# A change to a kernel

A Trainium2 kernel in raw Bass. Each change is traced through the code before it is run; then its result is given, and at the end why.

## The inputs

From the reference program:

~~~python
D_MODEL = 1024
BATCH = 1
SEQ = 256
DEPTH = 2
MEM_LEN = 256
GROUP_WIDTH = D_MODEL // 2
D_MIX = 3 * GROUP_WIDTH
MOBA_HEAD_DIM = 64
MOBA_HEADS = GROUP_WIDTH // MOBA_HEAD_DIM
MOBA_BLOCK = 256
MOBA_TOPK = 3
MOBA_Q_CHUNK = 16
HGRN_HEAD_DIM = 128
HGRN_HEADS = GROUP_WIDTH // HGRN_HEAD_DIM
HGRN_CHUNK = 64
MEM_HEAD_DIM = 128
MEM_HEADS = GROUP_WIDTH // MEM_HEAD_DIM
ROPE_THETA = 500000.0
ROPE_DIM = MOBA_HEAD_DIM // 4
NORM_EPS = 1e-6
IN_COLS = 3 * GROUP_WIDTH + 3 * GROUP_WIDTH + GROUP_WIDTH + D_MIX
CHUNK = 64
RMS_EPS = 1e-6
DN_HEADS = 4
DN_DK = 128
DN_DV = 128
DN_CONV = 4
DN_QKV = 2 * DN_HEADS * DN_DK + DN_HEADS * DN_DV
DN_VAL = DN_HEADS * DN_DV
RET_HEADS = 4
RET_DK = 128
RET_DV = 128
RET_QK = RET_HEADS * RET_DK
RET_VAL = RET_HEADS * RET_DV
ROPE_BASE = 10000.0
GN_EPS = 1e-5
POOL_WINDOWS = (2, 4, 8, 16)
POOL_GROUPS = 4
POOL_GROUP = 128
POOL_WIDTH = POOL_GROUPS * POOL_GROUP
N_BRANCH = 3
D_FF = -(-8 * D_MODEL // (3 * 256)) * 256
def setup_inputs(seed=0):
    out = dict(first_inputs(seed))
    for name, value in second_inputs(seed + 1).items():
        if name != "x":
            out[name + "_2"] = value
    return out
def setup_inputs(seed=0):
    import zlib
    import numpy as np
    out = dict(_drawn_inputs(seed))
    spreads = {}
    factors = {'moba_q_norm': 8.0,
     'moba_k_norm': 8.0,
     'hgrn_o_norm': 3.495,
     'mem_norm_g': 8.0,
     'mem_q_norm': 8.0,
     'mem_k_norm': 8.0,
     'hgrn_lb_logits': 3.122,
     'dn_out_norm_2': 3.759,
     'ret_out_norm_2': 3.28}
    for name, (base, spread) in spreads.items():
        noise = np.random.default_rng([zlib.crc32(name.encode()), seed]).standard_normal(out[name].shape)
        drawn = base * np.exp(spread * noise) if base else spread * noise
        out[name] = __import__('jax').numpy.asarray(drawn.astype(out[name].dtype))
    for name, factor in factors.items():
        out[name] = (out[name] * factor).astype(out[name].dtype)
    return out
~~~

## The kernel

This version passes the check below. Parts that the changes do not touch are left out, as marked.

~~~python
import numpy as np
import concourse.bass as bass
from concourse import mybir
from contextlib import ExitStack
P = 128
S = 256
TT = S // P
D = 1024
KD = D // P
DEPTH = 2
G = D // 2
MEM = 256
# ... lines 13 to 20 left out
SLOTS = 4
# ... lines 22 to 113 left out
GROUPS_2 = [("RQ", KD), ("RK", KD), ("Q", KD), ("K", KD), ("V", KD), ("RV", KD), ("PU", KD), ("RG", KD), ("DZ", KD)] \
    + [(f"G{j}", KD) for j in (2, 3, 4, 5, 0)] + [(f"BP{j}", NH) for j in range(2)] + [(f"BR{j}", NH) for j in range(2)] \
    + [("G1", KD)] + [(f"BD{j}", NH) for j in range(2)] \
    + [("M0", KD), ("M1", KD)] + [(f"F{j}", KD) for j in range(FF_G)] + [("E0", KF), ("E1", KF)]
GROUPS = [(f"A{l}.{g}", k) for l in range(DEPTH) for g, k in GROUPS_1] + [(f"B{l}.{g}", k) for l in range(DEPTH) for g, k in GROUPS_2]
GROUP_NO = {g: n for n, (g, _) in enumerate(GROUPS)}
# ... lines 120 to 123 left out
COL_2.update({f"G{j}": 4616 + 512 * j for j in range(6)})
BA_COL = 2048
def weight_units():
    out = []
    for g, (_, k) in enumerate(GROUPS):
# ... lines 129 to 135 left out
UNITS = weight_units()
SPLIT_MIX = {f"B{l}.{g}" for l in range(DEPTH) for g in COL_2}
SPLIT_A = {f"A{l}.{g}" for l in range(DEPTH) for g, _ in GROUPS_1}
BRANCHES = {f"B{l}.B{b}{j}" for l in range(DEPTH) for b in "PRD" for j in range(2)}
RING_MIX = SPLIT_MIX | BRANCHES
SPLIT = SPLIT_A | RING_MIX | {f"B{l}.{g}" for l in range(DEPTH) for g in ["M0", "M1"] + [f"F{j}" for j in range(FF_G)] + ["E0", "E1"]}
MIX_HI = 2
MIX_UNITS = {l: [u for u, (g, _, _) in enumerate(UNITS) if GROUPS[g][0] in RING_MIX and GROUPS[g][0][1] == str(l)] for l in range(DEPTH)}
AHEAD = 2
PART_K = 2
PARTS = [(u, k, min(PART_K, nk - k)) for u, (g, _, nk) in enumerate(UNITS) if GROUPS[g][0] in SPLIT for k in range(0, nk, PART_K)]
def halves_until(u):
    return sum(-(-nk // PART_K) for _, _, nk in UNITS[:u + 1])
def parts_until(u):
    return sum(1 for v, _, _ in PARTS if v <= u)
# ... lines 151 to 154 left out
def last_unit(group):
    return max(u for u, (g, _, _) in enumerate(UNITS) if g == GROUP_NO[group])
def first_unit(group):
    return min(u for u, (g, _, _) in enumerate(UNITS) if g == GROUP_NO[group])
def mixer_program(nc, w, out):
    F = mybir.dt.float32
# ... lines 161 to 165 left out
    with ctx:
        def sb(name, shape, dt=F):
            return ctx.enter_context(nc.sbuf_tensor(name, shape, dt))
        def sem(name):
            return ctx.enter_context(nc.semaphore(name))
        wt = sb("wt", [P, SLOTS, UNIT_K, F32_COLS])
        wt_byte = nc.sbuf_base - 4 * SLOTS * UNIT_K * F32_COLS
# ... lines 173 to 175 left out
        x = sb("x", [P, TT, D])
# ... lines 177 to 204 left out
        def region(at, *shape):
            n = int(np.prod(shape))
            assert at + n <= ARENA
            v = arena[:, at:at + n]
            if len(shape) == 1:
                return v
            names = "abcd"[:len(shape)]
            return v.rearrange(f"p ({' '.join(names)}) -> p {' '.join(names)}",
                               **{c: s for c, s in zip(names[:-1], shape[:-1])})
        R1 = {g: 1024 * n for n, g in enumerate(["QH", "FH", "IH", "QA", "KA", "VA", "QM", "Z0", "Z1", "Z2", "KM", "VM"])}
# ... lines 215 to 222 left out
        a_QT, a_KT, a_S, a_PT, a_o, a_hi = take(2048), take(1024), take(3072), take(3072), take(1024), take(2048)
        assert at <= ARENA, at
        mem_hat = region(a_memh, TT, KD, P)
        mem_s = region(a_memT, TT, KD, P)
        dtmp, etmp = region(a_memT, NH, S), region(a_memT + 1024, NH, S)
        qs, ks, cum = region(a_qs, NH, S), region(a_ks, NH, S), region(a_B, NH, S)
        qmul = [region(a_qm + 512 * i, NH, P) for i in range(2)]
        kmul = [region(a_km + 512 * i, NH, P) for i in range(2)]
        ks_back = region(a_km + 1024, NH, P)
        flips, both_st = region(a_lo, 2 * P), region(a_lo + 2 * P, NH, P)
# ... lines 233 to 238 stand in the diff
        xs = region(a_S, TT, D)
        sq = region(R1["KA"], 2048)
        o_tmp = region(a_o, TT, G)
        km_sq, qm_sq, z_sig = region(R1["Z0"], 8, P), region(a_S, 8, P), region(R1["KM"], TT, G)
        qk_sq = region(R1["Z0"], 2048)
        names_2 = ["Q", "K", "V", "DZ", "RQ", "RK", "RV", "RG", "PU", "G0", "G1", "G2", "G3", "G4", "G5"]
# ... lines 245 to 267 left out
        g_mp, g_fp = region(b_e + 2048, D), region(b_gf, D)
        pw = region(b_pw, 4, P)
        late_turns = region(b_turn, 4 * P)
        def turn(n):
            v = early_turns[:, (n - 1) * P:n * P] if n < 3 else late_turns[:, (n - 3) * P:(n - 2) * P]
            return v[:, None, :].to_broadcast([P, NH, P])
        xs2 = region(b_e, TT, D)
# ... lines 275 to 279 left out
        wt_rest = nc.alloc_sbuf_tensor_at("wt_rest", [P, SLOTS, UNIT_K, F32_COLS], FR, offset=wt_byte)
        wt_hi = [part(f"wt_hi{i}", [b_x + 2048, b_c + 1024, b_ml, b_kt][i], UNIT_K, F32_COLS) for i in range(SLOTS)]
# ... lines 282 to 288 left out
        mem_hi, mem_rest = part("mem_hi", a_PT, TT, KD, P), part("mem_rest", a_memT, TT, KD, P)
# ... lines 290 to 297 left out
        mres = region(R2["Q"], TT, D)
# ... lines 299 to 301 left out
        sum_hi = [part(f"sum_hi{j}", R2[f"G{4 + j}"], TT, 4, P) for j in range(2)]
        sum_rest = [part(f"sum_rest{j}", R2[f"G{2 + j}"], TT, 4, P) for j in range(2)]
        def reg(blk, g):
            return region((R1 if blk == "A" else R2)[g], TT, F32_COLS)
        def heads(v, n=NH):
            return v.rearrange("p t (h d) -> p (t h) d", h=n)
        gp = ctx.enter_context(nc.psum_tensor("gp", [P, 4, F32_COLS], F))
# ... lines 309 to 314 stand in the diff
        step_read = [sem(f"step_read{i}") for i in range(4)]
        pow_asked, pow_given = sem("pow_asked"), sem("pow_given")
        v_chain, a_chain = sem("v_chain"), sem("a_chain")
        out_done = sem("out_done")
        w_rounded, w_split = sem("w_rounded"), sem("w_split")
        named = {}
        pow_widths = []
        def sig(name):
            if name not in named:
                named[name] = sem(name)
            return named[name]
        def computed(step):
            return step_done, STEP_NO[step] + 1
        def read_out(step):
            return step_read[STEP_NO[step] % 4], STEP_NO[step] // 4 + 1
        def bank(step, *dims):
            v = mp[:, STEP_NO[step] % 4]
            if len(dims) == 2:
                n = dims[0] * dims[1]
                return v[:, 0:n].rearrange("p (a b) -> p a b", a=dims[0])
            return v[:, 0:dims[0]] if dims else v
        def group_bank(group, t):
            return gp[:, 2 * (GROUP_NO[group] % 2) + t]
        def summed(group):
            return w_used, halves_until(last_unit(group))
        def part_used(u, k):
            return w_used, halves_until(u - 1) + k // PART_K + 1
        def taken(group):
            return group_read[GROUP_NO[group] % 2], GROUP_NO[group] // 2 + 1
        def mixer_index(u):
            name = GROUPS[UNITS[u][0]][0]
            return MIX_UNITS[int(name[1])].index(u) if name in RING_MIX else None
        def first_index(u):
            return u - first_unit(f"A{GROUPS[UNITS[u][0]][0][1]}.KM")
        def rounded_part(u):
            if u == last_unit(f"A{DEPTH - 1}.O1"):
                return final_hi
            if GROUPS[UNITS[u][0]][0] in SPLIT_A:
                return out_hi[u % 2] if first_index(u) in (24, 25, 28, 29) else first_hi[u % 2]
            i = mixer_index(u)
            if i is None:
                return wt_hi[u % SLOTS]
            return wt_hi[i] if MIX_HI <= i < 2 * MIX_HI else mix_hi[i % MIX_HI]
        def rows_of(group, k, t):
            n = group[3:]
            if group in SPLIT_A and n in ("KM", "VM"):
                return mem_hi[:, t, k, :], mem_rest[:, t, k, :]
# ... lines 362 to 375 left out
            if n[0] == "F":
# ... lines 377 to 382 left out
        def group_banks(group):
            b = 2 * (GROUP_NO[group] % 2)
            return gp[:, b:b + 2, :]
# ... lines 386 to 389 left out
        def col(name, l):
            r0, k = COL_A[name]
            return cols[:, r0 + l * k:r0 + (l + 1) * k]
        def next_units(name):
            return [first_unit(name) + i for i in range(SLOTS)]
# ... lines 395 to 397 left out
        def unit_loads(u):
            g, k0, nk = UNITS[u]
            name = GROUPS[g][0]
            l, n = int(name[1]), name[3:]
            def piece(src, c0, width=F32_COLS, to=0):
                return (wt[:, u % SLOTS, 0:nk, to:to + width],
                        src[l, k0 * P:(k0 + nk) * P, c0:c0 + width].rearrange("(k p) n -> p k n", p=P))
            if name[0] == "A":
                if n in ("KM", "VM"):
                    return [piece(w["w_mem_kv"], 0 if n == "KM" else G)]
                if n[0] == "O":
                    return [piece(w["w_out"], G * int(n[1]))]
                return [piece(w["w_in"], COL_1[n])]
            if n in COL_2:
                return [piece(w["w_in_2"], COL_2[n])]
            j = int(n[-1]) if n[0] != "F" else int(n[1:])
            if n[0] == "B":
                return [piece(w[{"P": "w_branch_pool_2", "R": "w_branch_ret_2", "D": "w_branch_dn_2"}[n[1]]], G * j)]
            if n[0] == "M":
                return [piece(w["w_out_2"], G * j)]
            if n[0] == "F":
                return [piece(w["ffn_gate_2"], 256 * j, 256), piece(w["ffn_up_2"], 256 * j, 256, 256)]
            return [piece(w["ffn_down_2"], G * j)]
        slot_total = [0] * SLOTS
        unit_value = []
        for u in range(len(UNITS)):
            slot_total[u % SLOTS] += 16 * len(unit_loads(u))
            unit_value.append(slot_total[u % SLOTS])
# ... lines 426 to 434 stand in the diff
                                      ("lb", "hgrn_lb_logits"), ("pool_scale", "pool_scale_2")):
                        r0, k = COL_A[name]
                        sp.dma_start(small[r0:r0 + DEPTH * k, 0:P], w[src].rearrange("l (k p) -> (l k) p", p=P)).then_inc(loaded["rows"], 16)
                    sp.dma_start(small[0:TAP_ROWS, P:2 * P], w["dn_conv_2"].rearrange("l w (k p) -> (l w k) p", p=P)).then_inc(loaded["rows_b"], 16)
                    for name, src in (("ret_g", "ret_out_norm_2"), ("do_g", "dn_out_norm_2"), ("mq_g", "mem_q_norm"), ("mk_g", "mem_k_norm"),
                                      ("ho_g", "hgrn_o_norm")):
                        r0, k = COL_B[name]
                        sp.dma_start(small[r0:r0 + DEPTH * k, P:2 * P], w[src].rearrange("l (k p) -> (l k) p", p=P)).then_inc(loaded["rows_b"], 16)
                if u == SLOTS:
                    for c0, c1 in ((P, CONST_AT["cos"][0]), (CONST_AT["ret_decay"][0], CONST_AT["inv_freq"][0])):
                        sp.dma_start(const[:, c0:c1], w["shape_constants"][:, c0:c1]).then_inc(loaded["const"], 16)
                    c0 = LATER_AT["lower"][0]
                    sp.dma_start(flips, w["shape_constants"][:, c0:c0 + 2 * P]).then_inc(loaded["flips"], 16)
                    sp.dma_start(pos[:, :], w["positions"][0].rearrange("(t p) -> p t", p=P), allow_slow_non_contiguous=True).then_inc(loaded["gain1"], 16)
                    sp.dma_start(C("inv_freq"), w["shape_constants"][:, CONST_AT["inv_freq"][0]:CONST_COLS]).then_inc(loaded["gain1"], 16)
                    for l in range(DEPTH):
                        for dst, src in ((g_qk[:, l, 0], "moba_q_norm"), (g_qk[:, l, 1], "moba_k_norm"), (a_log[:, l], "dn_A_log_2"),
                                         (dt_bias[:, l], "dn_dt_bias_2")):
                            sp.dma_start(dst, w[src][l:l + 1].to_broadcast([P, dst.shape[1]])).then_inc(loaded["gain1"], 16)
                        sp.dma_start(w_ba[:, l], w["w_in_2"][l, :, BA_COL:BA_COL + 8].rearrange("(k p) n -> p k n", p=P)).then_inc(loaded["ba"], 16)
                if u >= SLOTS:
                    sp.wait_ge(w_used, halves_until(u - SLOTS))
                if u == last_unit(f"A{DEPTH - 1}.O1") + SLOTS:
                    c0 = LATER_AT["lower"][0]
                    sp.dma_start(lower, w["shape_constants"][:, c0:c0 + P]).then_inc(loaded["lower"], 16)
                if u == last_unit(f"A{DEPTH - 1}.O1") + 2 * SLOTS + 1:
                    c0 = LATER_AT["turn"][0]
                    for dst, c1 in ((early_turns, c0), (late_turns, c0 + 2 * P)):
                        sp.dma_start(dst, w["shape_constants"][:, c1:c1 + dst.shape[1]]).then_inc(loaded["masks"], 16)
                if u == last_unit(f"A{DEPTH - 1}.O1") + 2 * SLOTS:
                    c0, c1 = CONST_AT["cos"][0], CONST_AT["ret_decay"][0]
                    sp.dma_start(const[:, c0:c1], w["shape_constants"][:, c0:c1]).then_inc(loaded["const2"], 16)
                for dst, src in unit_loads(u):
                    sp.dma_start(dst, src).then_inc(w_loaded[u % SLOTS], 16)
            for t in range(TT):
                sp.wait_ge(sig("x_tile"), 2 * (3 * DEPTH) - TT + t + 1)
                sp.dma_start(out[0, t * P:(t + 1) * P, :], x[:, t, :]).then_inc(out_done, 16)
            sp.wait_ge(out_done, 16 * TT)
        @block.tensor
        def _(pe):
# ... lines 475 to 490 left out
            def split_part(n, t_range, tile_ready=None):
                u, k1, nk = PARTS[n]
                g, k0, _ = UNITS[u]
                group = GROUPS[g][0]
                hi, rest = rounded_part(u), wt_rest[:, u % SLOTS]
# ... lines 496 to 506 left out
                else:
                    for t in t_range:
                        if tile_ready is not None:
                            pe.wait_ge(*tile_ready(t))
# ... lines 511 to 517 left out
            def split_units(group, count, halfway=None, tile_ready=None):
                for _ in range(count):
                    u = state["unit"]
                    g, k0, _ = UNITS[u]
                    assert GROUPS[g][0] == group
                    state["unit"] += 1
                    if k0 == k_ends(group)[0] and g >= 2:
                        pe.wait_ge(group_read[g % 2], g // 2)
                    for n in range(parts_until(u - 1), parts_until(u)):
                        if halfway is not None and n > parts_until(u - 1):
                            halfway()
                        split_part(n, range(TT), tile_ready).then_inc(w_used, 1)
            def split_tail(count, between={}, signal=True, banks_of=None):
                first = state["unit"]
                state["unit"] += count
                for t in range(TT):
                    for u in range(first, first + count):
                        g, k0, _ = UNITS[u]
# ... lines 536 to 559 left out
            def rows_first(prefix, n):
                tile_taken(prefix, 0)
                def banks_of(g):
                    if n == DEPTH:
                        return sig("x_tile"), 2 * (n - 1) + 1
                    return sig("tile0_read"), 2 * (n - DEPTH - 1) + 1 + g - GROUP_NO[GROUPS[UNITS[state["unit"] - SLOTS][0]][0]]
                split_tail(SLOTS, {(0, 3): lambda: tile_transposes(prefix, n, 1), (1, 0): lambda: tile_taken(prefix, 1)}, signal=False, banks_of=banks_of)
            def x_transposes(names, src, n):
                for i in range(4):
# ... lines 569 to 581 stand in the diff
                begin("colB", (loaded["rows_b"], 16 * (1 + len(COL_B))))
# ... lines 583 to 593 stand in the diff
                split_units(s("FH"), 2)
                for t in range(TT):
                    transposes(s(f"kmT{t}"), [reg("A", "KM")[:, t, P * j:P * j + P] for j in range(4)], (sig("km_normed"), l + 1))
                for g in ("QH", "IH"):
                    split_units(s(g), 2)
                def hg_quad(step, keys, queries):
                    for h in range(NH):
# ... lines 601 to 610 left out
                def flip_values():
                    begin(s("ihr"), (loaded["flips"], 16))
# ... lines 613 to 619 left out
                km3 = reg("A", "KM").rearrange("p t (h m) -> p t h m", h=NH)
# ... lines 621 to 682 left out
                for src, n in (("QA", "qaT"), ("KA", "kaT")):
                    for t in range(TT):
                        transposes(s(f"{n}{t}"), [reg("A", src)[:, t, P * j:P * j + P] for j in range(4)], (sig("qk_rotated"), l + 1))
# ... lines 686 to 712 left out
            for l in range(DEPTH):
# ... lines 714 to 802 left out
                def pool_mix():
                    for i in range(2):
                        begin(s(f"py{i}"), read_out(s(f"pm{i}")), (loaded["early"], 16 * (l + 1)))
# ... lines 806 to 860 left out
                def sum_transposes(j):
                    for t in range(TT):
                        transposes(s(f"yT{2 * j + t}"), [reg("B", f"G{2 + j}")[:, t, P * q:P * q + P] for q in range(4)],
# ... lines 864 to 872 left out
                split_tail(SLOTS, {(0, 1): lambda: sum_transposes(1), (0, 2): lambda: sums_taken(1),
                                   (1, 2, "halfway"): lambda: tile_transposes(s("fT"), DEPTH + 2 * l + 1, 0)})
                rows_first(s("fT"), DEPTH + 2 * l + 1)
                def hid_transposes(j):
                    transposes(s(f"fh{j}"), [sg[:, j % 2, t, P * c:P * c + P] for c in range(2) for t in range(TT)], group_in(f"F{j}"))
# ... lines 878 to 881 left out
                for j in range(3, FF_G):
                    split_units(s(f"F{j}"), 1)
                    hid_transposes(j - 1)
                    split_units(s(f"F{j}"), 1)
# ... lines 886 to 891 left out
                split_units(s("E1"), -(-KF // UNIT_K) - SLOTS)
                split_tail(SLOTS, {(1, 2, "halfway"): lambda: tile_transposes(f"B{l + 1}.xT", DEPTH + 2 * l + 2, 0)} if l + 1 < DEPTH else {})
            assert state["unit"] == len(UNITS) and state["step"] == len(STEPS)
        @block.scalar
        def _(act):
# ... lines 897 to 901 left out
            def move(name, func=ACT.Copy, dst=None):
                act.wait_ge(*summed(name))
                dst = reg(name[0], name[3:]) if dst is None else dst
                nc.scalar.activation(dst, group_banks(name), func).then_inc(group_read[GROUP_NO[name] % 2], 1)
            def move_memory(name):
                act.wait_ge(*summed(name))
                for t in range(TT):
                    ins = nc.scalar.activation(reg("A", name[3:])[:, t], group_bank(name, t), ACT.Copy, scale=small[:, 504 + t:505 + t])
                ins.then_inc(group_read[GROUP_NO[name] % 2], 1)
            rounded = [0]
# ... lines 912 to 918 stand in the diff
                    elif GROUPS[UNITS[u][0]][0] in SPLIT_A:
                        n = first_index(u)
                        if n in (24, 25):
                            act.wait_ge(*computed(f"A{GROUPS[UNITS[u][0]][0][1]}.hg8"))
                        elif n > 25 or (u > n and n < 2):
                            act.wait_ge(*part_used(u - 4, k))
                        elif u >= 2:
                            act.wait_ge(*part_used(u - 2, k))
                    elif i is not None and i >= MIX_HI:
                        mixer = MIX_UNITS[int(GROUPS[UNITS[u][0]][0][1])]
                        if i < 2 * MIX_HI:
                            act.wait_ge(w_used, halves_until(mixer[0] - 1))
                        else:
                            act.wait_ge(*part_used(mixer[i - 2 * MIX_HI if i < 3 * MIX_HI else i - MIX_HI], k))
                    nc.scalar.activation(rounded_part(u)[:, k:k + nk, :], wt[:, u % SLOTS, k:k + nk, :], ACT.Copy)\
                        .then_inc(w_rounded, 1)
                    rounded[0] += 1
            def x_square(n, t, junk):
                if n > 0:
                    act.wait_ge(sig("x_tile"), 2 * (n - 1) + t + 1)
# ... lines 939 to 948 stand in the diff
                ins = nc.scalar.activation(region(R1["Z0"], TT, D)[:, t], region(a_S, TT, D)[:, t], ACT.Square, accum_out=small[:, 364 + t:365 + t])
            ins.then_inc(sig("mem_squared"), 1)
            for l in range(DEPTH):
                s = lambda n: f"A{l}.{n}"
                def round_until(i):
                    round_weights(parts_until(first_unit(s("KM")) + i))
                def evacuate(step, dst, src, scale=1.0):
                    act.wait_ge(*computed(s(step)))
                    nc.scalar.activation(dst, src, ACT.Copy, scale=scale).then_inc(step_read[STEP_NO[s(step)] % 4], 1)
                def y_rounded(j):
                    for t in range(TT):
                        act.wait_ge(*computed(s(f"yT{2 * j + t}")))
                        scale = 1.0 if j != 1 else col_b("ho_g", l)
                        nc.scalar.activation(gated_hi[j][:, t], bank(s(f"yT{2 * j + t}"), 4, P), ACT.Copy, scale=scale).then_inc(sig("y_rounded"), 1)
                def gate_sigmoid(j):
                    act.wait_ge(*taken(s(f"Z{j}")))
                    if j == 2:
                        act.wait_ge(*computed(s("ms3")))
# ... lines 967 to 992 left out
                                                       bias=small[:, 400 + 4 * t + h:401 + 4 * t + h],
                                                       accum_out=small[:, 408 + 4 * t + h:409 + 4 * t + h])
                        ins.then_inc(step_read[STEP_NO[s(f"ms{h}")] % 4], 1)
                if l == 0:
                    act.wait_ge(loaded["x"], 16)
                for t in range(TT):
# ... lines 999 to 1005 stand in the diff
                round_until(2)
                round_until(3)
                for t in range(TT):
                    act.wait_ge(*read_out(s(f"xT{2 * t}")))
                    act.wait_ge(*read_out(s(f"xT{2 * t + 1}")))
                    nc.scalar.activation(first_hT_hi[:, t], hT[:, t], ACT.Copy).then_inc(sig("first_rounded"), 1)
                act.wait_ge(sig("mem_rstd"), 1)
                move_memory(s("KM"))
                act.wait_ge(*taken(s("KM")))
                nc.scalar.activation(km_sq, heads(reg("A", "KM")), ACT.Square).then_inc(sig("km_squared"), 1)
# ... lines 1016 to 1024 left out
                move(s("FH"), dst=cum.rearrange("p (b c) s -> p b (c s)", b=2))
                round_until(7)
                round_weights(parts_until(first_unit(s("KM")) + 8) - 1)
# ... lines 1028 to 1032 left out
                for t in range(TT):
                    evacuate(f"kmT{t}", reg("A", "KM")[:, t, :], bank(s(f"kmT{t}")), small[:, 508 + l:509 + l])
# ... lines 1035 to 1069 left out
                for t in range(TT):
                    st = s(f"qaT{t}")
                    act.wait_ge(*computed(st))
# ... lines 1073 to 1078 left out
                for t in range(TT):
                    act.wait_ge(*computed(s(f"hgo{t}")))
                    nc.scalar.activation(region(a_B, TT, G)[:, t], bank(s(f"hgo{t}")), ACT.Square).then_inc(sig("ho_squared"), 1)
# ... lines 1082 to 1095 left out
                if l + 1 < DEPTH:
                    act.wait_ge(*computed(s("oa1")))
                    for t in range(TT):
                        act.wait_ge(sig("mem_gained"), 4 + t + 1)
                        nc.scalar.activation(mem_hi[:, t], mem_s[:, t], ACT.Copy).then_inc(sig("mem_rounded"), 1)
# ... lines 1101 to 1107 left out
            def h_round(prefix, gain, t, dst):
                for i in (2 * t, 2 * t + 1):
                    st = f"{prefix}{i}"
                    act.wait_ge(*computed(st))
                    for k in range(4):
                        ins = nc.scalar.activation(dst[:, t, 4 * (i % 2) + k, :], bank(st, 4, P)[:, k, :], ACT.Copy,
                                                   scale=gain[:, 4 * (i % 2) + k:4 * (i % 2) + k + 1])
                    ins.then_inc(sig("h_rounded"), 1)
            for l in range(DEPTH):
                s = lambda n: f"B{l}.{n}"
                def next_rows(t, n, upcoming, rows_out):
                    if t == 1 and upcoming:
                        round_weights(parts_until(upcoming[2]) - 1)
# ... lines 1121 to 1151 left out
                def evacuate(step, dst, src, scale=1.0):
                    act.wait_ge(*computed(s(step)))
                    nc.scalar.activation(dst, src, ACT.Copy, scale=scale).then_inc(step_read[STEP_NO[s(step)] % 4], 1)
# ... lines 1155 to 1183 left out
                act.dma_start(pw, w["pool_w_2"][l].rearrange("g c d -> c g d")).then_inc(loaded["early"], 16)
                act.dma_start(g_fp, w["ffn_post_norm_2"][l:l + 1].to_broadcast([P, D])).then_inc(loaded["late"], 16)
                round_until(13)
                for j, g in enumerate("QKV"):
                    for t in range(TT):
                        st = s(f"bT{j}{t}")
                        act.wait_ge(*computed(st))
# ... lines 1191 to 1202 left out
                for n, g in enumerate(("DZ", "G2", "G3", "G4", "G5", "G0", None)):
# ... lines 1204 to 1207 left out
                    if g is not None:
                        move(s(g), ACT.Sigmoid if g[0] == "G" else ACT.Copy)
                    if n == 0:
                        act.wait_ge(*taken(s("RG")))
                        nc.scalar.activation(region(b_x, TT, G), reg("B", "RG"), ACT.Sigmoid).then_inc(sig("out_sig"), 1)
                        act.wait_ge(*taken(s("DZ")))
                        nc.scalar.activation(region(b_x + 1024, TT, G), reg("B", "DZ"), ACT.Sigmoid).then_inc(sig("out_sig"), 1)
# ... lines 1215 to 1223 left out
                    if n == 4:
                        for i in range(2):
                            act.wait_ge(*computed(s(f"py{i}")))
                            for q in range(2):
                                ins = nc.scalar.activation(po_hi[:, 2 * i + q, :], bank(s(f"py{i}"), 2, S)[:, q, :], ACT.Copy,
                                                           scale=col("pool_scale", l)[:, 2 * i + q:2 * i + q + 1])
                            ins.then_inc(sig("po_rounded"), 1)
                def round_retention(t):
                    act.wait_ge(*computed(s(f"oT_r{t}")))
# ... lines 1233 to 1236 left out
                act.dma_start(g_mp, w["mix_post_norm_2"][l:l + 1].to_broadcast([P, D])).then_inc(loaded["late"], 16)
# ... lines 1238 to 1246 left out
                for t in range(TT):
                    act.wait_ge(*computed(s(f"oT_d{t}")))
# ... lines 1249 to 1251 left out
                def round_sum(j):
                    for t in range(TT):
                        act.wait_ge(*computed(s(f"yT{2 * j + t}")))
# ... lines 1255 to 1259 left out
                result((s("M0"), s("M1")), DEPTH + 2 * l, next_units(s("F0")),
                       lambda t: h_round(s("fT"), col("ffn_pre", l), t, hT_hi))
                def turned(j):
                    act.wait_ge(*computed(s(f"fh{j}")))
                    nc.scalar.activation(hid_hi[:, j], bank(s(f"fh{j}"), 2, S), ACT.Copy).then_inc(sig("turned"), 1)
                for j in range(FF_G):
                    round_weights(parts_until(last_unit(s(f"F{j}")) + AHEAD))
                    if j > 1:
                        turned(j - 2)
                    act.wait_ge(*summed(s(f"F{j}")))
                    gate = group_banks(s(f"F{j}"))[:, :, 0:S]
# ... lines 1271 to 1273 left out
                round_weights(parts_until(last_unit(s("E1"))))
                if l + 1 < DEPTH:
                    result((s("E0"), s("E1")), DEPTH + 2 * l + 1, next_units(f"B{l + 1}.RQ"),
                           lambda t: h_round(f"B{l + 1}.xT", col("mix_pre", l + 1), t, mix_hT_hi))
# ... lines 1278 to 1280 left out
        def _(dve):
# ... lines 1282 to 1289 left out
            def mul(o, i0, i1):
                return nc.vector.tensor_tensor(o, i0, i1, ALU.mult)
            def add(o, i0, i1):
                return nc.vector.tensor_tensor(o, i0, i1, ALU.add)
            def sub(o, i0, i1):
                return nc.vector.tensor_tensor(o, i0, i1, ALU.subtract)
            def ask(src, n, scale, eps, at=0):
                pow_widths.append((at, n))
                nc.vector.tensor_scalar(rs_in[:, at:at + n], src, scale, eps, ALU.mult, ALU.add).then_inc(pow_asked, 1)
                return len(pow_widths), at, n
            def given(asked):
                count, at, n = asked
                dve.wait_ge(pow_given, count)
                return rs_out[:, at:at + n]
            def rstd(src, n, scale, eps):
                return given(ask(src, n, scale, eps))
            halved = [0]
            def weight_rests(count):
                while halved[0] < count:
                    u, k, nk = PARTS[halved[0]]
                    dve.wait_ge(w_rounded, halved[0] + 1)
                    sub(wt_rest[:, u % SLOTS, k:k + nk, :], wt[:, u % SLOTS, k:k + nk, :], rounded_part(u)[:, k:k + nk, :].bitcast(F))\
                        .then_inc(w_split, 1)
                    halved[0] += 1
            def over(v2, n, d):
                return v2[:, :, None].to_broadcast([P, n, d])
            def head_norm(vw, n, d, gain, scale, eps, tmp2):
                v(mul(tmp2, vw, vw))
                v(nc.vector.tensor_reduce(small[:, 420:420 + n], tmp2, X, ALU.add))
                r = rstd(small[:, 420:420 + n], n, scale, eps)
                v(mul(vw, vw, over(r, n, d)))
                if gain is not None:
                    v(mul(vw, vw, gain))
            def absolute(o, i):
# ... lines 1324 to 1344 stand in the diff
            copy(small[:, 504:506], r).then_inc(sig("mem_rstd"), 1)
            def rotation_angles():
                dve.wait_ge(loaded["ident"], 16)
                dve.wait_ge(loaded["gain1"], 16 * (2 + 4 * DEPTH))
                pf, ang, turns = small[:, 288:290], small[:, 304:320].rearrange("p (t j) -> p t j", t=2), small[:, 352:360]
                an = small[:, 304:320]
                red, co, tr = small[:, 320:336], small[:, 336:352], small[:, 440:456]
                v(nc.vector.tensor_scalar(pf, pos[:, :], 1.0, None, ALU.mult))
                v(mul(ang, pf[:, :, None].to_broadcast([P, 2, ROT]), C("inv_freq")[:, None, :].to_broadcast([P, 2, ROT])))
# ... lines 1354 to 1361 left out
            def zeros():
                dve.wait_ge(sig("rot_ready"), 1)
                v(copy(rot[:, :, 2:4, :], rot[:, :, 0:2, :]))
                dve.wait_ge(loaded["const"], 16 * 2)
                dve.wait_ge(loaded["ba"], 16 * DEPTH)
                v(copy(w_ba_parts[:, :, :, 0:8], w_ba[:, :, :, :]))
                sub(w_ba_parts[:, :, :, 8:16], w_ba[:, :, :, :], w_ba_parts[:, :, :, 0:8].bitcast(F)).then_inc(sig("ba_split"), 1)
            def normed_T(step, src_gain, dst):
                dve.wait_ge(*computed(step))
                evac(mul(dst, bank(step, 4, P), src_gain[:, :, None].to_broadcast([P, 4, P])), step)
            def norm_tile(n, t, dst, meanwhile=None):
                dve.wait_ge(sig("x_sq"), 2 * n + t + 1)
                asked = ask(small[:, 360 + t:361 + t], 1, 1.0 / D, 1e-6)
# ... lines 1375 to 1377 left out
                nc.vector.tensor_scalar(dst[:, t], x[:, t], r[:, 0:1], None, ALU.mult).then_inc(sig("x_normed"), 1)
            rows_split = [0]
            def h_rest(prefix, gain, t, hi, rest):
                for i in (2 * t, 2 * t + 1):
# ... lines 1382 to 1384 left out
                    for k in range(4):
                        c = 4 * (i % 2) + k
                        ins = nc.vector.scalar_tensor_tensor(rest[:, t, c, :], bank(st, 4, P)[:, k, :], gain[:, c:c + 1],
                                                             hi[:, t, c, :].bitcast(F), ALU.mult, ALU.subtract)
                    evac(ins, st)
            def next_rows(t, n, upcoming, rows_out):
                if t == 1 and upcoming:
                    weight_rests(parts_until(upcoming[2]) - 1)
                if n < 3 * DEPTH:
                    norm_tile(n, t, xs2, (lambda: weight_rests(parts_until(upcoming[2]))) if t == 1 and upcoming else None)
                if upcoming and t == 0:
                    rows_out(t)
                    weight_rests(parts_until(upcoming[0]))
                elif upcoming:
                    weight_rests(parts_until(upcoming[3]))
                    rows_out(t)
            def scale_memory(l):
                for t in range(TT):
                    mul(mem_s[:, t], mem_hat[:, t], col("mem_norm_g", l)[:, :, None].to_broadcast([P, KD, P])).then_inc(sig("mem_gained"), 1)
            def memory_rests():
                for t in range(TT):
                    dve.wait_ge(sig("mem_rounded"), 4 + t + 1)
                    sub(mem_rest[:, t], mem_s[:, t], mem_hi[:, t].bitcast(F)).then_inc(sig("mem_scaled"), TT)
            for l in range(DEPTH):
                s = lambda n: f"A{l}.{n}"
                def rests_until(i):
                    weight_rests(parts_until(first_unit(s("KM")) + i))
# ... lines 1412 to 1414 left out
                if l == 0:
                    for t in range(TT):
                        norm_tile(0, t, xs)
                    dve.wait_ge(*computed("colA"))
                    evac(copy(cols[:, 16:COL_A_ROWS], bank("colA", COL_A_ROWS)[:, 16:COL_A_ROWS]), "colA")
                    dve.wait_ge(*computed("colB"))
# ... lines 1421 to 1426 left out
                for i in range(4):
                    t, q = divmod(i, 2)
                    normed_T(s(f"xT{i}"), col("norm_g", l)[:, 4 * q:4 * q + 4], hT[:, t, 4 * q:4 * q + 4, :])
                for t in range(TT):
                    dve.wait_ge(sig("first_rounded"), TT * l + t + 1)
                    sub(first_hT_rest[:, t], hT[:, t], first_hT_hi[:, t].bitcast(F)).then_inc(sig("first_split"), 1)
                rests_until(3)
                dve.wait_ge(sig("km_squared"), l + 1)
                km = heads(reg("A", "KM"))
# ... lines 1436 to 1446 left out
                if l == 0:
                    zeros()
                    dd, e = small[:, 480:488], small[:, 488:496]
                    v(sub(dd[:, 0:4], col("lb", 1), col("lb", 0)))
                    v(sub(dd[:, 4:8], col("lb", 0), col("lb", 1)))
# ... lines 1452 to 1455 left out
                weight_rests(parts_until(first_unit(s("KM")) + 8) - 1)
                dve.wait_ge(sig("hg_ln"), l + 1)
                v(nc.vector.scalar_tensor_tensor(etmp, cum, 0.0, dtmp, ALU.min, ALU.subtract))
                if l > 0:
                    v(add(etmp, etmp, lbs[:, 4:8][:, :, None].to_broadcast([P, NH, S])))
# ... lines 1461 to 1477 left out
                def diff(n):
                    m = 2 ** (n - 1)
                    ends = cum.rearrange("p h (c i) -> p h c i", i=64)[:, :, :, 63:64].rearrange("p h c o -> p h (c o)")
                    if n <= 6:
                        b = cum.rearrange("p h (b m) -> p (h b) m", m=2 * m)
                        dv = dtmp.rearrange("p h (b m) -> p (h b) m", m=2 * m)
                        sub(dv, b, b[:, :, m - 1:m].to_broadcast([P, 1024 // (2 * m), 2 * m])).then_inc(sig("hg_diff"), 1)
                    else:
                        c4 = cum.rearrange("p h (c i) -> p (h c) i", i=64)
                        d4 = dtmp.rearrange("p h (c i) -> p (h c) i", i=64)
                        if n == 7:
                            v(copy(d4[:, 1::2, :], c4[:, 1::2, :]))
                            sub(d4[:, 0::2, :], c4[:, 0::2, :], c4[:, 0::2, 63:64].to_broadcast([P, 8, 64])).then_inc(sig("hg_diff"), 1)
                        else:
# ... lines 1492 to 1498 left out
                            sub(d5[:, :, 0, :], c5[:, :, 0, :], two.to_broadcast([P, NH, 64])).then_inc(sig("hg_diff"), 1)
# ... lines 1500 to 1517 left out
                def collect(n):
                    st = s(f"hg{n}")
                    dve.wait_ge(*computed(st))
# ... lines 1521 to 1526 left out
                def collect_tile(t):
                    dst = hst[:, 0] if t == 0 else hst[:, 1, :, ::-1]
                    v(nc.vector.copy_predicated(dst, over_heads(upper if t == 0 else first_lower), both_st))
                    st = s(f"hg0_{t}")
                    dve.wait_ge(*computed(st))
                    evac(nc.vector.copy_predicated(dst, over_heads(ident), bank(st, NH, P)), st)
                def attn_scores(h0):
                    for h in range(h0, h0 + 4):
                        dve.wait_ge(*computed(s(f"sc{h}")))
# ... lines 1536 to 1562 left out
                if l == 0:
                    dve.wait_ge(loaded["flips"], 16)
# ... lines 1565 to 1590 left out
                for h in range(NH):
                    dve.wait_ge(*computed(s(f"ms{h}")))
# ... lines 1593 to 1611 left out
                for t in range(TT):
                    st = s(f"om{t}")
                    dve.wait_ge(*computed(st))
# ... lines 1615 to 1639 left out
                for t in range(TT):
                    st = s(f"oa{t}")
                    dve.wait_ge(*computed(st))
# ... lines 1643 to 1677 left out
            for l in range(DEPTH):
# ... lines 1679 to 1682 left out
                def add_result(names, gain, n, upcoming=(), rows_out=None):
# ... lines 1684 to 1688 left out
                    def squared(count):
                        dve.wait_ge(sig("res_sq"), 4 * border + count)
# ... lines 1691 to 1727 left out
                def silu(j):
                    dve.wait_ge(sig("conv_sig"), 3 * l + j + 1)
                    src, sg3, dst = (z[:, 4 * j:4 * j + 4, :] for z in (cT3, e3, conv))
# ... lines 1731 to 1735 left out
                dve.wait_ge(*computed(s("ba")))
# ... lines 1737 to 1739 left out
                dve.wait_ge(*computed(s("bat")))
# ... lines 1741 to 1752 left out
                copy(gbc, gates[:, :, None].to_broadcast([P, 8, P])).then_inc(sig("gates_ready"), 1)
# ... lines 1754 to 1756 left out
                dve.wait_ge(*computed(s("cg")))
                v(copy(small[:, 56:64], bank(s("cg"))[:, 0:8]))
                evac(sub(small[:, 64:72], bank(s("cg"))[:, 8:16], small[:, 56:64]), s("cg"))
                dve.wait_ge(*computed(s("gb0")))
                evac(sub(decay[:, 0], bank(s("gb0"), NH, P), over(small[:, 56:60], NH, P)), s("gb0"))
                dve.wait_ge(*computed(s("gb1")))
# ... lines 1763 to 1801 left out
                dve.wait_ge(loaded["masks"], 16 * 2)
# ... lines 1803 to 1806 left out
                for t, dst in enumerate((both_m, late_m)):
                    dve.wait_ge(*computed(s(f"mm{t}")))
# ... lines 1809 to 1811 left out
                for t in range(TT):
                    dve.wait_ge(*computed(s(f"at{t}")))
# ... lines 1814 to 1818 left out
                dve.wait_ge(*computed(s("mi")))
# ... lines 1820 to 1823 left out
                for n in range(len(LEVELS)):
                    if n > 1:
                        st = s(f"T{n}")
                        dve.wait_ge(*computed(st))
                        evac(mul(left_inv, bank(st, NH, P), turn(n)), st)
                    rests_until(17 + 2 * n)
                    if n > 0:
                        st = s(f"Z{n}")
                        dve.wait_ge(*computed(st))
# ... lines 1833 to 1836 left out
                        else:
                            for t in range(TT):
                                mul(invT[:, t], both_inv, upper_lower[:, t][:, None, :].to_broadcast([P, NH, P])).then_inc(sig("inverse"), 1)
                    if n < 6:
                        rests_until(18 + 2 * n)
                    if n == 0:
                        dve.wait_ge(loaded["const2"], 16)
# ... lines 1844 to 1860 left out
                    if n == 2:
                        for i, dst in enumerate((rst[:, 0], rst[:, 1], rst_late[:, :, :])):
                            dve.wait_ge(*computed(s(f"rs{i}")))
# ... lines 1864 to 1884 left out
                def gate_pool(j):
                    n = s(f"BP{j}")
                    dve.wait_ge(*summed(n))
                    dve.wait_ge(*group_in(f"G{2 + j}"))
                    gt = reg("B", f"G{2 + j}")
                    mul(gt, gt, group_banks(n)).then_inc(group_read[GROUP_NO[n] % 2], 1)
                def add_branch(b, g0, j):
                    n = s(f"{b}{j}")
                    dve.wait_ge(*group_in(f"G{g0 + j}"))
# ... lines 1894 to 1943 left out
                dve.wait_ge(loaded["late"], 16 * 2 * (l + 1))
# ... lines 1945 to 1968 left out
        def _(pool):
# ... lines 1970 to 1994 left out
~~~

## The check

Each version is built for the chip and then run in the instruction-level simulator with its race detector on. The run must end, and the outputs must be finite and agree with the reference within bounds. A version can fail by a data race, a semaphore race, a deadlock, NaN or inf, wrong values, a read of memory that it has not written, or a refusal by the build. The simulator fills memory that was never written with NaN and refuses most reads of bytes that still belong to an earlier tile. The race detector takes semaphore waits and drains, with what follows from them, as order. Queue order serves between TensorE's matmuls and transposes, except in the row-tile case below; on another engine it does not order a compute instruction's write after an earlier compute instruction's read, whatever the distance. It also counts as data races, when nothing orders them, two engines on one PSUM bank and 32-partition quadrant, reads included; two matmuls from different row tiles of one tiling mode into one bank and quadrant; and two Pool instructions in which different Q7 cores both read or both write the same 16 partitions, the cores being counted from each operand's start partition. A wait on an engine's compute instruction covers its earlier compute instructions. Most reads of SBUF or PSUM bytes last written under another tensor's name are refused, padding included.

## Change 1, to the kernel above

~~~diff
--- before.py
+++ after.py
@@ -233,6 +233,7 @@
         first_lower, flip = flips[:, 0:P], flips[:, P:2 * P]
         hst, hst_off = region(a_st, TT, NH, P), region(a_sto, NH, P)
         restart = region(a_rm, 1024)
+        idle_tile = region(a_o, P)
         QT, KT = region(a_QT, NH_A, S), region(a_KT, 4, S)
         sco, prT = region(a_S, NH_A, 384), region(a_PT, NH_A, 384)
         msc, mprT = region(a_S, NH, TT, MEM), region(a_PT, NH, 4, P)
@@ -309,6 +310,7 @@
         mp = ctx.enter_context(nc.psum_tensor("mp", [P, 4, F32_COLS], F))
         loaded = {n: sem("loaded_" + n) for n in ("ident", "const", "const2", "gain0", "rows", "rows_b", "x", "mem0", "mem1", "gain1", "early", "late", "ba", "flips", "lower", "masks")}
         w_loaded = [sem(f"w_loaded{i}") for i in range(SLOTS)]
+        first_part = sem("first_part")
         w_used = sem("w_used")
         group_read = [sem(f"group_read{i}") for i in range(2)]
         step_done = sem("step_done")
@@ -426,9 +428,13 @@
         @block.sync
         def _(sp):
             sp.dma_start(const[:, 0:P], w["shape_constants"][:, 0:P]).then_inc(loaded["ident"], 16)
-            for t in range(TT):
-                sp.dma_start(region(a_S, TT, D)[:, t], w["mem"][0, t * P:(t + 1) * P, :]).then_inc(loaded[f"mem{t}"], 16)
-            for u in range(len(UNITS)):
+            for q in range(2):
+                sp.dma_start(region(a_S, TT, D)[:, :, G * q:G * q + G], w["mem"][0][:, G * q:G * q + G].rearrange("(t p) d -> p t d", p=P))\
+                    .then_inc(loaded[f"mem{q}"], 16)
+                (dst, src), = unit_loads(0)
+                sp.dma_start(dst[:, PART_K * q:PART_K * q + PART_K], src[:, PART_K * q:PART_K * q + PART_K])\
+                    .then_inc(first_part if q == 0 else w_loaded[0], 16)
+            for u in range(1, len(UNITS)):
                 if u == 2:
                     sp.dma_start(x[:, :, :], w["x"][0].rearrange("(t p) d -> p t d", p=P)).then_inc(loaded["x"], 16)
                     for name, src in (("norm_g", "norm_g"), ("mix_pre", "mix_pre_norm_2"), ("ffn_pre", "ffn_pre_norm_2"),
@@ -569,13 +575,19 @@
                     t, q = divmod(i, 2)
                     transposes(names(i), [src[:, t, (4 * q + j) * P:(4 * q + j + 1) * P] for j in range(4)],
                                (sig("x_normed"), 2 * n + t + 1))
+            def keep_clock(count):
+                for _ in range(count):
+                    nc.tensor.transpose(gp[:, 3, 0:P], idle_tile, idle_tile)
+            pe.wait_ge(sig("idle_tile"), 1)
+            keep_clock(6)
             pe.wait_ge(loaded["ident"], 16)
             begin("colM", (loaded["gain0"], 16))
             end(nc.tensor.transpose(bank("colM")[:, 0:16], small[0:16, 0:P], ident[0:16, 0:16]))
+            keep_clock(9)
             for i in range(4):
-                t, q = divmod(i, 2)
+                q, t = divmod(i, 2)
                 transposes(f"memT{i}", [region(a_S, TT, D)[:, t, (4 * q + j) * P:(4 * q + j + 1) * P] for j in range(4)],
-                           (loaded[f"mem{t}"], 16))
+                           (loaded[f"mem{q}"], 16))
             def columns():
                 begin("colA", (loaded["rows"], 16 * 5))
                 end(nc.tensor.transpose(bank("colA")[:, 0:COL_A_ROWS], small[0:COL_A_ROWS, 0:P], ident[0:COL_A_ROWS, 0:COL_A_ROWS]))
@@ -583,11 +595,11 @@
                 end(nc.tensor.transpose(bank("colB")[:, 0:COL_B_ROWS], small[0:COL_B_ROWS, P:2 * P], ident[0:COL_B_ROWS, 0:COL_B_ROWS]))
             for l in range(DEPTH):
                 s = lambda n: f"A{l}.{n}"
-                split_units(s("KM"), 1, tile_ready=lambda t: (sig("mem_scaled"), 4 * l + TT * (t + 1)))
+                split_units(s("KM"), 1, tile_ready=lambda t: (sig("mem_scaled"), t + 1 if l == 0 else 4 * l + TT * (t + 1)))
                 if l == 0:
                     columns()
                     pe.wait_ge(sig("cleared"), 1)
-                split_units(s("KM"), 1)
+                split_units(s("KM"), 1, tile_ready=lambda t: (sig("mem_scaled"), 4 * l + TT + t + 1 if l == 0 else 4 * l + 4))
                 x_transposes(lambda i: s(f"xT{i}"), xs, l)
                 split_units(s("VM"), 2)
                 pe.wait_ge(sig("first_split"), TT * (l + 1))
@@ -912,7 +924,7 @@
             def round_weights(count):
                 while rounded[0] < count:
                     u, k, nk = PARTS[rounded[0]]
-                    act.wait_ge(w_loaded[u % SLOTS], unit_value[u])
+                    act.wait_ge(*((first_part, 16) if u == 0 and k == 0 else (w_loaded[u % SLOTS], unit_value[u])))
                     i = mixer_index(u)
                     if u == last_unit(f"A{DEPTH - 1}.O1"):
                         act.wait_ge(*summed(f"A{DEPTH - 1}.Z0"))
@@ -939,10 +951,12 @@
                 nc.scalar.activation(junk, x[:, t, :], ACT.Square, accum_out=small[:, 360 + t:361 + t]).then_inc(sig("x_sq"), 1)
             act.dma_start(small[0:16, 0:P], w["mem_norm_g"].rearrange("l (k p) -> (l k) p", p=P)).then_inc(loaded["gain0"], 16)
             for i in range(4):
-                t, q = divmod(i, 2)
+                q, t = divmod(i, 2)
                 act.wait_ge(sig("mem_gained"), i + 1)
-                if i == 3:
+                if i == 1:
                     round_weights(1)
+                if i == 2:
+                    round_weights(2)
                 nc.scalar.activation(mem_hi[:, t, 4 * q:4 * q + 4, :], mem_s[:, t, 4 * q:4 * q + 4, :], ACT.Copy).then_inc(sig("mem_rounded"), 1)
             round_weights(parts_until(1))
             for t in range(TT):
@@ -999,7 +1013,7 @@
                     x_square(l, t, sq[:, t * D:(t + 1) * D])
                 if l == 0:
                     for i in range(4):
-                        t, q = divmod(i, 2)
+                        q, t = divmod(i, 2)
                         nc.scalar.activation(mem_hat[:, t, 4 * q:4 * q + 4, :], bank(f"memT{i}", 4, P), ACT.Copy)\
                             .then_inc(step_read[STEP_NO[f"memT{i}"] % 4], 1)
                     act.wait_ge(sig("cleared"), 1)
@@ -1324,21 +1338,21 @@
                 return nc.vector.scalar_tensor_tensor(o, i, -1.0, i, ALU.mult, ALU.max)
             def copy(o, i):
                 return nc.vector.tensor_copy(o, i)
+            nc.vector.memset(idle_tile, 0.0).then_inc(sig("idle_tile"), 1)
             v(nc.vector.memset(minus_half[:, :], -0.5))
             dve.wait_ge(*computed("colM"))
             evac(copy(cols[:, 0:16], bank("colM", 16)), "colM")
-            for i in range(4):
-                t, q = divmod(i, 2)
-                dve.wait_ge(*computed(f"memT{i}"))
-                mul(mem_s[:, t, 4 * q:4 * q + 4, :], bank(f"memT{i}", 4, P),
-                    col("mem_norm_g", 0)[:, 4 * q:4 * q + 4][:, :, None].to_broadcast([P, 4, P])).then_inc(sig("mem_gained"), 1)
-            for i in range(4):
-                t, q = divmod(i, 2)
-                if i == 2:
-                    weight_rests(1)
-                dve.wait_ge(sig("mem_rounded"), i + 1)
-                sub(mem_rest[:, t, 4 * q:4 * q + 4, :], mem_s[:, t, 4 * q:4 * q + 4, :], mem_hi[:, t, 4 * q:4 * q + 4, :].bitcast(F))\
-                    .then_inc(sig("mem_scaled"), 1)
+            for q in range(2):
+                for t in range(TT):
+                    dve.wait_ge(*computed(f"memT{TT * q + t}"))
+                    mul(mem_s[:, t, 4 * q:4 * q + 4, :], bank(f"memT{TT * q + t}", 4, P),
+                        col("mem_norm_g", 0)[:, 4 * q:4 * q + 4][:, :, None].to_broadcast([P, 4, P])).then_inc(sig("mem_gained"), 1)
+                for t in range(TT):
+                    dve.wait_ge(sig("mem_rounded"), TT * q + t + 1)
+                    sub(mem_rest[:, t, 4 * q:4 * q + 4, :], mem_s[:, t, 4 * q:4 * q + 4, :], mem_hi[:, t, 4 * q:4 * q + 4, :].bitcast(F))\
+                        .then_inc(sig("mem_scaled"), 1)
+                    if q == 0:
+                        weight_rests(t + 1)
             weight_rests(parts_until(1))
             dve.wait_ge(sig("mem_squared"), 1)
             r = rstd(small[:, 364:366], 2, 1.0 / D, 1e-6)
~~~

### Trace

1. The hunks in the diff's order.
- Hunk 1: `idle_tile = region(a_o, P)`, 128 fp32 columns of the arena.
- Hunk 2: a new semaphore `first_part`.
- Hunk 3 (sync): `mem` is loaded by column halves on `loaded["mem0"]` and `loaded["mem1"]`. Unit 0 is loaded in two parts, on `first_part` and `w_loaded[0]`, and the main loop starts at 1.
- Hunk 4 (tensor): `keep_clock` transposes into `gp[:, 3, 0:P]`, 6 then 9 of them. The `memT{i}` order becomes half-major.
- Hunk 5 (tensor): `tile_ready` counts on `mem_scaled` for both KM units.
- Hunk 6 (scalar): part 0 of unit 0 waits on `first_part`.
- Hunk 7 (scalar): the `mem_hi` rounding becomes half-major, with `round_weights(1)` at i = 1 and `round_weights(2)` at i = 2.
- Hunk 8 (scalar): the `mem_hat` copies become half-major.
- Hunk 9 (vector): memset of `idle_tile`, then muls and subs interleaved per half, with `weight_rests(t + 1)` inside half 0.

2. `idle_tile`: who writes it before PE reads it? `nc.vector.memset(idle_tile, 0.0).then_inc(sig("idle_tile"), 1)` is the write, and `pe.wait_ge(sig("idle_tile"), 1)` stands before `keep_clock(6)`. Both sides use the arena name. The region is 128 of the 1024 columns taken for `a_o`, so no space is added. The operands are fp32 [128,128] from SBUF and the output is fp32 in PSUM, one 512-byte run in one bank, which is legal for TensorE.

3. Can an idle transpose collide in `gp` bank 3? At the start no group has been summed, so no engine has reason to read gp[3]. The later writer there is the odd group's matmuls on TensorE itself, all full-height here, and queue order serves between those. Any reader of that group waits through `summed`, whose increments come from later PE instructions. Stale `has_written` bits would matter only if the group's first matmul lacked its clearing flag, and the flag arguments are in left-out lines. Nothing printed points to a fault.

4. Could ACT's first weight rounding overwrite `a_o` while PE still reads it? The place of `first_hi` is left out. ACT reaches `round_weights(1)` only after `mem_gained` >= 2. The second increment needs `computed("memT1")`, and PE issues memT1 after both `keep_clock` calls. A wait on an engine's compute instruction covers its earlier compute instructions, so that possible overlap is ordered. Pool's clearing writes are in left-out lines, so nothing is concluded about them.

5. Sync loads. For q = 0, `mem[:, :, 0:512]` goes to both tiles with `mem0` +16, and `dst[:, 0:2]` of unit 0 with `first_part` +16. For q = 1, columns 512:1024 raise `mem1` by 16, and `dst[:, 2:4]` raises `w_loaded[0]` by 16. `unit_loads(0)` is KM, a single piece, so the one-element unpacking holds. `unit_value[0]` is 16 and that of unit 4 is 32, which agree with one increment of 16 for unit 0. The two parts sit on different semaphores, so the danger of two in-flight DMAs filling one count does not arise between them. ACT takes part k = 0 on `first_part` and k = 2 on `w_loaded[0]` >= 16; each wait matches the bytes read.

6. The transposes. With `q, t = divmod(i, 2)`, memT0 is (q0,t0), memT1 (q0,t1), memT2 (q1,t0), memT3 (q1,t1), each waiting `loaded[f"mem{q}"]`. DVE reads `memT{TT * q + t}`, the same numbering, and ACT's `mem_hat` loop uses it too. The square of the raw memory follows ACT's wait for `mem_gained` 4, which follows memT3 and therefore both loads.

7. `mem_scaled` at PE. Unit 0 covers k 0..3, which is half 0: values 1 and 2 for t = 0, 1. Unit 1 covers half 1: 0 + 2 + t + 1 = 3, 4. For l = 1, `memory_rests` adds 2 per tile, giving 6 and 8; unit 0 waits 6 and 8, unit 1 waits 8. The counts fit.

8. Vector against scalar, half 0, by hand. The lists at the start are:
- DVE: mul (q0,t0) makes `mem_gained` 1; mul (q0,t1) makes it 2.
- DVE, t = 0: waits `mem_rounded` >= 1, subtracts, `mem_scaled` 1, then `weight_rests(1)`, which waits `w_rounded` >= 1.
- DVE, t = 1: waits `mem_rounded` >= 2, subtracts, `mem_scaled` 2, then `weight_rests(2)`, which has `halved[0]` = 1 and so `dve.wait_ge(w_rounded, halved[0] + 1)`, that is >= 2.
- DVE, only afterwards: the q = 1 muls, giving `mem_gained` 3 and 4.
- ACT, i = 0: waits `mem_gained` >= 1, rounds, `mem_rounded` 1.
- ACT, i = 1: waits >= 2, `round_weights(1)` makes `w_rounded` 1, rounds, `mem_rounded` 2.
- ACT, i = 2: `act.wait_ge(sig("mem_gained"), i + 1)`, that is >= 3, and only then `round_weights(2)`.

9. Who can raise `w_rounded` to 2 before DVE passes its wait? The increment is in `round_weights`, one per part. `rounded[0]` starts at 0 and goes to 1 at i = 1, since the loop stops at `count`. The second part is issued at i = 2, behind `mem_gained` >= 3. Who can raise `mem_gained` to 3? The increments at this stage are the four muls of the DVE block; `scale_memory` is later on the same engine. The third mul is in the q = 1 trip, behind DVE's own `weight_rests(2)`.

10. Is either wait conditional? `if q == 0: weight_rests(t + 1)` includes t = 1, because TT is 2. PARTS holds (0, 0, 2) and (0, 2, 2) for unit 0, so entry 1 exists and the while loop runs. ACT's wait precedes the `if i == 2` in the same body. DVE waits for ACT's second rounding and ACT waits for DVE's third mul: a cycle of two, independent of DMA arrival times. The old code had no such cycle: all four muls preceded `weight_rests(1)`.

11. The rest stops behind it. PE may do unit 0's first part but waits for the second part's rest on every path that uses `w_split`; sync stalls on `w_used` at unit 4. No other engine breaks the cycle in the printed lines.

12. Weighing. The idle transposes, the split load and the reordered counts close on their waits. The cycle at `w_rounded` 2 and `mem_gained` 3 is met on every schedule, very early, before any output exists. The forecast is that the run never ends: DVE in `weight_rests(2)`, ACT at i = 2.

Verdict before the run: it deadlocks (chance of passing: 2 in 100).

### Result

The version deadlocked.

~~~text
DeadlockException: Deadlock detected!
simulate(): machine quiescent with 29 timeline(s) still parked — deadlock:
  core 0 I-10597: parked on SemWait { wait: SyncWait { sync_type: semaphore, id: 134, ant_name: Some("w_rounded"), wait_mode: sem_ge_imm, wait_value: Some(2), wait_reg: None }, receive_overhead_ns: 7 }
  core 0 I-126: parked on SemWait { wait: SyncWait { sync_type: semaphore, id: 121, ant_name: Some("w_used"), wait_mode: sem_ge_imm, wait_value: Some(2), wait_reg: None }, receive_overhead_ns: 0 }
  core 0 I-13130: parked on SemWait { wait: SyncWait { sync_type: semaphore, id: 129, ant_name: Some("pow_asked"), wait_mode: sem_ge_imm, wait_value: Some(1), wait_reg: None }, receive_overhead_ns: 35 }
[cut]
~~~

## Trying a fix

Steps 8 to 10 found this cycle. The wait for `w_rounded` at 2 is DVE's in `weight_rests(2)`; the wait for `w_used` at 2 is sync's at u = 4, a follower. `round_weights(2)` must precede ACT's wait for `mem_gained` 3; moving it there keeps DVE's half-wise order.

~~~diff
--- before.py
+++ after.py
@@ -953,9 +953,9 @@
             for i in range(4):
                 q, t = divmod(i, 2)
+                if i == 2:
+                    round_weights(2)
                 act.wait_ge(sig("mem_gained"), i + 1)
                 if i == 1:
                     round_weights(1)
-                if i == 2:
-                    round_weights(2)
                 nc.scalar.activation(mem_hi[:, t, 4 * q:4 * q + 4, :], mem_s[:, t, 4 * q:4 * q + 4, :], ACT.Copy).then_inc(sig("mem_rounded"), 1)
             round_weights(parts_until(1))
~~~

After `mem_rounded` 2, ACT needs only `w_loaded[0]` at 16, which sync raises behind no wait, so `w_rounded` reaches 2 and DVE goes on to its third mul. No count changes. The early write stays behind `mem_gained` 2 and so behind the idle transposes. The remaining risk is a race hidden by the deadlock, likely between `idle_tile` and left-out accesses to the arena, such as Pool's clearing. Chance of passing: 85 in 100.

The patched version passed the check.

The pass confirms the cycle and shows no second fault in the simulator; the patched version was not run on a chip. The patch cures: it adds no wait and keeps every part of the change. The try's "must precede" is too strong: DVE's `weight_rests(2)` could instead follow the q = 1 muls. As patched, those muls still wait for the second load of unit 0.

## Why change 1 failed

The rule comes from the code: two in-order instruction streams must not each wait for an increment that stands behind the other's wait. Before the change DVE issued all four muls ahead of its first weight rest, so ACT's waits for `mem_gained` depended on no weight rounding. A chip would hang too, since these are ordinary semaphore waits; the Trainium skill's page "Debugging Trainium Hangs" lists unsatisfiable waits as a cause.

The trace in hindsight. The forecast before the first run was right, by the real cause. Steps 8 and 9 decided it, and step 10 showed that neither wait is conditional; all three hold. The counts recheck: `mem_scaled` 1, 2, 3, 4 in layer 0 and 6, 8 in layer 1; `unit_value` 16 for unit 0 and 32 for unit 4; `halves_until(0)` is 2. Step 3 rested on left-out matmul flags, step 11 on the left-out `w_split` wait of PE, and step 4 left Pool's clearing writes open. The deadlock settled none of these. The patched version keeps the idle transposes, 6 and 9 of them, so its pass supports the memory and count checks of steps 2 to 7, in the simulator only.

To carry over. When a change interleaves work of two engines that was batched before, write each engine's waits and increments in program order and check that no awaited value stands behind a wait of its producer that only an increment after the waiting engine's own wait can meet. A producer may wait on the other engine first, as DVE does for `mem_rounded` before its third mul, if that increment comes earlier in the other engine's order. A call placed just after a wait instead of just before it can close the cycle.
